# A change to a kernel

A Trainium2 kernel in Tile. Each change is traced through the code before it is run; then its result is given, and at the end why.

## The inputs

From the reference program:

~~~python
D_MODEL = 1024
BATCH = 1
SEQ = 512
DEPTH = 2
DEC_BATCH = 8
DEC_SEQ = 1
PAST_LEN = 2048
PAGE_SIZE = 128
N_A_LAYERS = DEPTH // 2
N_B_LAYERS = DEPTH - N_A_LAYERS
HEAD_DIM = 64
N_HEADS = D_MODEL // HEAD_DIM
N_KV_HEADS = 4
GROUP = N_HEADS // N_KV_HEADS
ROT_DIM = HEAD_DIM // 4
ROPE_THETA = 500000.0
WINDOW = 128
BLOCK = 128
CONV_WIDTH = 3
FFN_HIDDEN = -(-8 * D_MODEL // (3 * 256)) * 256
PLE_DIM = 256
RMS_EPS = 1e-6
NEG_INF = -1e30
kernel_name = "yoco_shortconv_swa_sink_decoder_step"
_drawn_inputs = setup_inputs
def setup_inputs(seed: int = 0) -> dict:
    key = jax.random.key(seed)
    ks = iter(jax.random.split(key, 40))
    f32 = jnp.float32
    def nrm(shape, scale):
        return jax.random.normal(next(ks), shape, f32) * scale
    w_buf = min(WINDOW, PAST_LEN)
    qw = N_HEADS * HEAD_DIM
    kvw = N_KV_HEADS * HEAD_DIM
    return {
        "x_prompt": nrm((BATCH, SEQ, D_MODEL), 1.0),
        "x_sample": nrm((DEC_BATCH, DEC_SEQ, D_MODEL), 1.0),
        "state_conv": nrm((N_A_LAYERS, DEC_BATCH, CONV_WIDTH - 1, D_MODEL), 1.0),
        "cache_k_win": nrm((DEC_BATCH, w_buf, N_KV_HEADS, HEAD_DIM), 1.0),
        "cache_v_win": nrm((DEC_BATCH, w_buf, N_KV_HEADS, HEAD_DIM), 1.0),
        "p_prompt": nrm((DEPTH, BATCH, SEQ, PLE_DIM), 1.0),
        "p_sample": nrm((DEPTH, DEC_BATCH, DEC_SEQ, PLE_DIM), 1.0),
        "norm_mix_g": 1.0 + nrm((DEPTH, D_MODEL), 0.02),
        "norm_ffn_g": 1.0 + nrm((DEPTH, D_MODEL), 0.02),
        "norm_ple_g": 1.0 + nrm((DEPTH, D_MODEL), 0.02),
        "kv_norm_g": 1.0 + nrm((D_MODEL,), 0.02),
        "final_norm_g": 1.0 + nrm((D_MODEL,), 0.02),
        "conv_w_in": nrm((N_A_LAYERS, D_MODEL, 3 * D_MODEL), D_MODEL ** -0.5),
        "conv_w": nrm((N_A_LAYERS, CONV_WIDTH, D_MODEL), CONV_WIDTH ** -0.5),
        "conv_w_out": nrm((N_A_LAYERS, D_MODEL, D_MODEL), D_MODEL ** -0.5),
        "w_k": nrm((D_MODEL, kvw), D_MODEL ** -0.5),
        "w_v": nrm((D_MODEL, kvw), D_MODEL ** -0.5),
        "w_q": nrm((N_B_LAYERS, D_MODEL, qw), D_MODEL ** -0.5),
        "sinks": nrm((N_B_LAYERS, N_HEADS), 0.5),
        "w_o": nrm((N_B_LAYERS, qw, D_MODEL), qw ** -0.5),
        "ffn_w_gate": nrm((DEPTH, D_MODEL, FFN_HIDDEN), D_MODEL ** -0.5),
        "ffn_w_up": nrm((DEPTH, D_MODEL, FFN_HIDDEN), D_MODEL ** -0.5),
        "ffn_w_down": nrm((DEPTH, FFN_HIDDEN, D_MODEL), FFN_HIDDEN ** -0.5),
        "ple_w_proj": nrm((DEPTH, PLE_DIM, D_MODEL), PLE_DIM ** -0.5),
        "ple_w_gate": nrm((DEPTH, D_MODEL, D_MODEL), D_MODEL ** -0.5),
    }
def setup_inputs(seed=0):
    import zlib
    import numpy as np
    out = dict(_drawn_inputs(seed))
    spreads = {}
    factors = {'norm_ffn_g': 3.933,
     'norm_ple_g': 64.0,
     'kv_norm_g': 8.374,
     'final_norm_g': 7.779,
     'sinks': 24.807}
    for name, (base, spread) in spreads.items():
        noise = np.random.default_rng([zlib.crc32(name.encode()), seed]).standard_normal(out[name].shape)
        drawn = base * np.exp(spread * noise) if base else spread * noise
        out[name] = __import__('jax').numpy.asarray(drawn.astype(out[name].dtype))
    for name, factor in factors.items():
        out[name] = (out[name] * factor).astype(out[name].dtype)
    return out
~~~

## The kernel

This version passes the check below.

~~~python
from contextlib import ExitStack
import numpy as np
import concourse.bacc as bacc
import concourse.bass as bass
import concourse.tile as tile
from concourse import mybir
from concourse.bass_utils import run_bass_kernel_spmd
F32 = mybir.dt.float32
F32R = mybir.dt.float32r
I32 = mybir.dt.int32
BF16 = mybir.dt.bfloat16
AF = mybir.ActivationFunctionType
ALU = mybir.AluOpType
AX = mybir.AxisListType
D = 1024
S = 512
NB = 8
T = S + NB
TH = T // 2
KD = D // 128
FF = 2816
MF = FF // 128
PLE = 256
KP = PLE // 128
HD = 64
NH = 16
NKV = 4
GR = NH // NKV
WIN = 128
PAST = 2048
ROT = 16
THETA = 500000.0
EPS = 1e-6
NEG = -1e30
WARM = 9
MID = 7
AHEAD = 7
FILL = ((1, 3, 1, 9), (1, 0, 0, 0), (0, 2, 2, 1), (0, 1, 0, 1),
        (1, 2, 4, 1), (0, 2, 0, 6), (2, 0, 0, 1), (9, 0, 0, 6),
        (2, 5, 4, 0), (6, 0, 1, 3), (0, 0, 1, 3), (0, 1, 1, 2),
        (0, 1, 0, 1), (0, 2, 2, 3), (1, 0, 0, 2), (1, 0, 0, 1),
        (0, 4, 0, 2), (7, 1, 4, 8),)
SAMPLE_AT = (12, 42)
N_MIX0, N_FFN0, N_PLE0, N_KV, N_MIX1, N_FFN1, N_PLE1, N_FIN = range(8)
def _program(nc, a, o):
    with tile.TileContext(nc) as tc, ExitStack() as ctx:
        cp = ctx.enter_context(tc.tile_pool(name="const", bufs=1))
        ap = ctx.enter_context(tc.tile_pool(name="acts", bufs=1))
        tp = ctx.enter_context(tc.tile_pool(name="temps", bufs=6))
        sp = ctx.enter_context(tc.tile_pool(name="small", bufs=4))
        wr = ctx.enter_context(tc.tile_pool(name="wraw", bufs=3))
        wp = ctx.enter_context(tc.tile_pool(name="wpair", bufs=4))
        pp = ctx.enter_context(tc.tile_pool(name="ps2", bufs=1, space=bass.MemoryType.PSUM))
        pq = ctx.enter_context(tc.tile_pool(name="ps1", bufs=1, space=bass.MemoryType.PSUM))
        V, A, G, TE = nc.vector, nc.scalar, nc.gpsimd, nc.tensor
        def const(name, shape):
            t = cp.tile(shape, F32, tag=name, name=name)
            nc.sync.dma_start(t, a[name])
            return t
        def temp(name, dt=F32, shape=None):
            return tp.tile(shape or [128, T], dt, tag="t", name=name)
        banks = {"tags": "ABC", "i": 0}
        def ps2(name):
            tags = banks["tags"]
            banks["i"] += 1
            return pp.tile([128, 2, 512], F32, tag=tags[banks["i"] % len(tags)], name=name)
        def ps1(name, shape=None):
            return pq.tile(shape or [128, 512], F32, tag="b", bufs=1, name=name)
        def halves(t):
            return t.rearrange("p (a c) -> p a c", a=2)
        def slot(tag, shape, dt, name):
            return ap.tile(shape, dt, tag=tag, name=name)
        warm = sp.tile([128, 1], F32, tag="warm", bufs=1, name="warm")
        G.memset(warm, 0.0)
        A.copy(warm, warm)
        def preload(func, after):
            t = sp.tile([128, 1], F32, tag="pre", name=f"pre{func.name}")
            A.activation(t, after[:, :1], func, scale=0.0)
        zero = slot("E0", [128, 512], BF16, "zero")
        G.memset(zero, 0.0)
        pw = ps1("warmup")
        for _ in range(WARM):
            TE.matmul(pw, zero[:, :128], zero, start=True, stop=True)
        h = [cp.tile([128, T], F32, tag=f"h{k}", name=f"h{k}") for k in range(KD)]
        nc.sync.dma_start(h[0], a["xT"][:, 0, :])
        gains = cp.tile([128, 8, KD], F32, tag="gains", name="gains")
        A.dma_start(gains, a["gains"])
        ones = cp.tile([128, 128], F32, tag="ones", name="ones")
        G.memset(ones, 1.0 / D)
        unit = cp.tile([128, 1], F32, tag="unit", name="unit")
        G.memset(unit, 1.0)
        g8 = cp.tile([128, KD], F32, tag="g8", name="g8")
        V.tensor_scalar(g8, gains[:, N_MIX1, :], HD ** -0.5, None, ALU.mult)
        def gain(n, k):
            return g8[:, k:k + 1] if n == N_MIX1 else gains[:, n, k:k + 1]
        def xpair(i, name):
            t = slot(f"X{i}", [128, 2, T], F32R, name)
            return t[:, 0, :], t[:, 1, :]
        DTAGS = ["E2", "E3", "E4", "E5", "E0", "E1"] + [f"D{i}" for i in range(3, 11)]
        def dpairs(n, first, name):
            out, i = [], first
            while len(out) < n:
                tag = DTAGS[i]
                i += 1
                w = 1 if tag[0] == "E" else 2
                t = slot(tag, [128, w, 2, T], F32R, f"{name}{tag}")
                out += [(t[:, q, 0, :], t[:, q, 1, :]) for q in range(w)]
            return out[:n]
        def split_to(pair, src):
            A.copy(pair[0], src)
            V.tensor_tensor(pair[1], src, pair[0].bitcast(F32), ALU.subtract)
        def prep(pair, n, k):
            A.mul(pair[0], h[k], gain(n, k))
            V.scalar_tensor_tensor(pair[1], h[k], gain(n, k), pair[0].bitcast(F32), ALU.mult, ALU.subtract)
        def wsplit(w, name, step=8, dst=None):
            kt = w.shape[1]
            res = []
            for k0 in range(0, kt, step):
                n = min(step, kt - k0)
                raw = wr.tile([128, 8, 128], F32, tag="raw", name=f"{name}r{k0}")
                nc.sync.dma_start(raw[:, :n], w[:, k0:k0 + n, :])
                for q0 in range(0, n, 4):
                    q = min(4, n - q0)
                    if dst is None:
                        pr = wp.tile([128, 2, 4, 128], F32R, tag="pair", name=f"{name}p{k0 + q0}")
                    else:
                        pr = dst[:, :, k0 + q0:k0 + q0 + q]
                    A.copy(pr[:, 0, :q], raw[:, q0:q0 + q])
                    V.tensor_tensor(pr[:, 1, :q], raw[:, q0:q0 + q], pr[:, 0, :q].bitcast(F32), ALU.subtract)
                    res += [(pr[:, 0, i, :], pr[:, 1, i, :]) for i in range(q)]
            return res
        def dense_k(ps, ws, xs, k):
            (wh, wl), (xh, xl) = ws[k], xs[k]
            for i, (l, r) in enumerate(((wh, xh), (wh, xl), (wl, xh))):
                for c in range(2):
                    TE.matmul(ps[:, c, :TH], l, r[:, c * TH:(c + 1) * TH],
                              start=(k == 0 and i == 0), stop=(k == len(ws) - 1 and i == 2))
        def dense(w, xs, name, mid=None, ws=None):
            ps = ps2(name)
            ws = ws or wsplit(w, name)
            for k in range(len(ws)):
                if mid and k in mid:
                    mid[k]()
                dense_k(ps, ws, xs, k)
            return ps[:, :, :TH]
        def to_sbuf(ps, name):
            t = temp(name)
            A.copy(halves(t), ps)
            return halves(t)
        def products(ps, ws, xs, cols, mid=None):
            n = len(ws)
            for k in range(n):
                if mid and k in mid:
                    mid[k]()
                (wh, wl), (xh, xl) = ws[k], xs[k]
                for i, (l, r) in enumerate(((wh, xh), (wh, xl), (wl, xh))):
                    TE.matmul(ps, l, r[:, cols], start=(k == 0 and i == 0), stop=(k == n - 1 and i == 2))
        class Norm:
            def __init__(self, name, cols=slice(0, T)):
                self.name, self.cols, self.n, self.sq = name, cols, 0, None
                self.w = cols.stop - cols.start
                self.acc = cp.tile([128, T], F32, tag="acc" if cols.start or self.w == T else "r2", name=f"acc{name}")
            def add(self, k, last=False):
                x, acc = h[k][:, self.cols], self.acc[:, :self.w]
                if last:
                    self.sq = temp(f"sq{self.name}{k}")[:, :self.w]
                    A.activation(self.sq, x, AF.Square)
                elif self.n == 0:
                    A.activation(acc, x, AF.Square)
                else:
                    sq = temp(f"sq{self.name}{k}")[:, :self.w]
                    A.activation(sq, x, AF.Square)
                    V.tensor_tensor(acc, acc, sq, ALU.add)
                self.n += 1
            def newton(self, x, yi, y, e):
                with tc.high_priority():
                    self.newton_(x, yi, y, e)
            def newton_(self, x, yi, y, e):
                V.tensor_scalar(yi, x.bitcast(I32), 1, None, ALU.logical_shift_right)
                V.tensor_scalar(y.bitcast(I32), yi, -1.0, 1597463007.0, ALU.mult, ALU.add)
                for _ in range(3):
                    V.scalar_tensor_tensor(e, y, -0.5, y, ALU.mult, ALU.mult)
                    V.tensor_tensor(e, e, x, ALU.mult)
                    V.scalar_tensor_tensor(y, e, 1.5, y, ALU.add, ALU.mult)
            def finish(self):
                nm_ = self.name
                x, yi, e = temp(f"x{nm_}"), temp(f"yi{nm_}", I32), temp(f"e{nm_}")
                self.r = cp.tile([128, T], F32, tag="r", name=f"r{nm_}")
                for c, tag in enumerate("ob"):
                    cols = slice(c * TH, (c + 1) * TH)
                    ms = pq.tile([128, 512], F32, tag=tag, name=f"ms{nm_}{c}")[:, :TH]
                    TE.matmul(ms, ones, self.acc[:, cols], start=True, stop=True)
                    V.tensor_scalar(x[:, cols], ms, EPS, None, ALU.add)
                self.newton(x, yi, self.r, e)
            def start(self):
                nm_, w = self.name, self.w
                q, at = (104, range(0, T, 104)) if w == T else (88, (0, 86, 172))
                nq = len(at)
                ms = ps1(f"ms{nm_}", [128, 16])
                for c, t0 in enumerate(at):
                    TE.matmul(ms[:q, c:c + 1], self.acc[:, t0:t0 + q], ones[:, :1], start=True, stop=self.sq is None)
                    if self.sq is not None:
                        TE.matmul(ms[:q, c:c + 1], self.sq[:, t0:t0 + q], ones[:, :1], start=False, stop=True)
                x, yi, y, e = (sp.tile([128, 8], d, tag=f"n{i}", bufs=1, name=f"n{i}{nm_}")[:q, :nq]
                               for i, d in enumerate((F32, I32, F32, F32)))
                V.tensor_scalar(x, ms[:q, :nq], EPS, None, ALU.add)
                self.newton(x, yi, y, e)
                self.yr = yr = sp.tile([128, 2, 8], F32R, tag="nr", bufs=1, name=f"nr{nm_}")
                V.tensor_copy(yr[:q, 0, :nq], y)
                V.tensor_tensor(yr[:q, 1, :nq], y, yr[:q, 0, :nq].bitcast(F32), ALU.subtract)
                self.at, self.q = at, q
            def spread(self):
                nm_, w, yr, at, q = self.name, self.w, self.yr, self.at, self.q
                nq = len(at)
                if w == T:
                    self.r = cp.tile([128, T], F32, tag="r", name=f"r{nm_}")
                for lo, hi, tag in ((0, min(nq, 4), "o"), (4, nq, "b")):
                    if hi <= lo:
                        continue
                    ps = pq.tile([128, 512], F32, tag=tag, name=f"rb{nm_}{lo}")
                    for c in range(lo, hi):
                        t0 = at[c] - at[lo]
                        for i in range(2):
                            TE.matmul(ps[:, t0:t0 + q], yr[:q, i, c:c + 1].broadcast_to([q, 128]), identr[:q, :q],
                                      start=(i == 0), stop=(i == 1))
                    if w == T:
                        A.copy(self.r[:, lo * q:hi * q], ps[:, :(hi - lo) * q])
                    else:
                        self.r = ps[:, :w]
        def resid(m, ps, norm, nid, pair):
            V.tensor_tensor(halves(h[m]), halves(h[m]), ps, ALU.add)
            after(m, norm, nid, pair)
        def after(m, norm, nids, pairs):
            norm.add(m)
            for nid, pr in zip(nids, pairs):
                prep(pr[m], nid, m)
        cx = [xpair(k, f"cx{k}") for k in range(KD)]
        w00 = wsplit(a["w_in"][0], "w00", 4)
        prep(cx[0], N_MIX0, 0)
        for k in range(1, KD):
            nc.sync.dma_start(h[k], a["xT"][:, k, :])
        for k in range(1, KD):
            prep(cx[k], N_MIX0, k)
        w01 = wsplit(a["w_in"][1], "w01")
        nm = Norm("c")
        sq = [temp(f"sqg{q}") for q in range(2)]
        for q in range(5):
            A.activation(sq[min(q, 1)], h[q], AF.Square)
            if q:
                G.tensor_tensor(sq[0], sq[0], sq[1], ALU.add)
        for k in range(5, KD):
            nm.add(k)
        V.tensor_tensor(nm.acc, nm.acc, sq[0], ALU.add)
        ident = const("ident", [128, 128])
        identr = cp.tile([128, 128], F32R, tag="identr", name="identr")
        A.copy(identr, ident)
        convw = const("convw", [128, 3, KD])
        cstate = const("cstate", [128, KD, 2, NB])
        tabc = const("tabc", [128, T])
        tabs = const("tabs", [128, T])
        mask = const("mask", [128, 2 * WIN])
        sinkb = const("sinkb", [128, NH])
        sinkr = const("sinkr", [64, 2])
        nsink = cp.tile([128, NH], F32, tag="nsink", name="nsink")
        V.tensor_scalar(nsink, sinkb, -1.0, None, ALU.mult)
        cs = cp.tile([128, KD, 2 + 2 * NB], F32, tag="cs", name="cs")
        G.tensor_copy(cs[:, :, 2 + NB:], cstate[:, :, 1, :])
        yx = dpairs(KD, 0, "y")
        for j in range(KD):
            pc = dense(a["w_in"][3 * j], cx, f"pc{j}", ws=w00 if j == 0 else None)
            px_ = dense(a["w_in"][3 * j + 1], cx, f"px{j}", {MID: nm.finish} if j == 0 else None, w01 if j == 0 else None)
            if j == 0:
                r = nm.r
                r2 = cp.tile([128, T], F32, tag="r2", name="r2")
                V.tensor_tensor(r2, r, r, ALU.mult)
            u = temp(f"u{j}")
            if j == 0:
                A.copy(halves(u), pc)
                V.tensor_tensor(halves(u), px_, halves(u), ALU.mult)
                V.tensor_tensor(u, u, r2, ALU.mult)
            else:
                V.tensor_tensor(halves(u), px_, halves(r2), ALU.mult)
                V.tensor_tensor(halves(u), pc, halves(u), ALU.mult)
            w = [convw[:, q, j:j + 1] for q in range(3)]
            c = temp(f"c{j}")
            A.mul(c, u, w[2])
            V.scalar_tensor_tensor(c[:, 1:S], u[:, 0:S - 1], w[1], c[:, 1:S], ALU.mult, ALU.add)
            V.scalar_tensor_tensor(c[:, 2:S], u[:, 0:S - 2], w[0], c[:, 2:S], ALU.mult, ALU.add)
            V.scalar_tensor_tensor(c[:, S:], cstate[:, j, 1, :], w[1], c[:, S:], ALU.mult, ALU.add)
            V.scalar_tensor_tensor(c[:, S:], cstate[:, j, 0, :], w[0], c[:, S:], ALU.mult, ALU.add)
            G.tensor_copy(cs[:, j, :2 + NB], u[:, S - 2:])
            V.tensor_tensor(c, c, r, ALU.mult)
            pb = dense(a["w_in"][3 * j + 2], cx, f"pb{j}")
            if j == 0:
                b0 = temp("b0")
                A.copy(halves(b0), pb)
                V.tensor_tensor(c, b0, c, ALU.mult)
            else:
                V.tensor_tensor(halves(c), pb, halves(c), ALU.mult)
            split_to(yx[j], c)
        nc.sync.dma_start(o["cs"], cs)
        def ffn(i, fx, nf):
            dp = slot("DP", [128, KP, 2, T], F32R, f"p{i}")
            pe = [(dp[:, q, 0, :], dp[:, q, 1, :]) for q in range(KP)]
            hid = dpairs(MF, 0, f"hid{i}")
            for m in range(MF):
                pg = dense(a["w_gate"][i, m], fx, f"g{i}{m}", {MID: nf.finish} if m == 0 else None)
                t = temp(f"tg{i}{m}")
                V.tensor_tensor(halves(t), pg, halves(nf.r), ALU.mult)
                A.activation(t, t, AF.Silu)
                pu = dense(a["w_up"][i, m], fx, f"u{i}{m}")
                u = temp(f"tu{i}{m}")
                V.tensor_tensor(halves(u), pu, halves(nf.r), ALU.mult)
                V.tensor_tensor(u, t, u, ALU.mult)
                split_to(hid[m], u)
            for q in range(KP):
                pt = temp(f"pt{i}{q}")
                nc.sync.dma_start(pt, a["pT"][i, :, q, :])
                split_to(pe[q], pt)
            px = [xpair(k, f"px{i}{k}") for k in range(KD)]
            nq = Norm(f"q{i}")
            for m in range(KD):
                if m == 2:
                    preload(AF.Sigmoid, h[0])
                pd = dense(a["w_down"][i, m], hid, f"d{i}{m}")
                resid(m, pd, nq, ((N_PLE0, N_PLE1)[i],), (px,))
            return px, pe, nq
        fx = [xpair(k, f"fx0{k}") for k in range(KD)]
        nf = Norm("f0")
        for m in range(KD):
            if m == 2:
                preload(AF.Silu, h[0])
            po = dense(a["w_out"][m], yx, f"po{m}")
            resid(m, po, nf, (N_FFN0,), (fx,))
        px, pe, nq = ffn(0, fx, nf)
        kx, mx = dpairs(KD, 0, "kx"), dpairs(KD, 7, "mx")
        nk = Norm("k")
        pg = {}
        for i in range(KD + 1):
            if i < KD:
                pg[i] = dense(a["w_pgate"][0, i], px, f"pg0{i}", {MID: nq.finish} if i == 0 else None)
                if i == 0:
                    pg[i] = to_sbuf(pg[i], "pg00s")
            m = i - 1
            if m < 0:
                continue
            t = temp(f"tq0{m}")
            V.tensor_tensor(halves(t), pg[m], halves(nq.r), ALU.mult)
            A.activation(t, t, AF.Sigmoid)
            pj = dense(a["w_proj"][0, m], pe, f"pj0{m}")
            V.tensor_tensor(halves(t), pj, halves(t), ALU.mult)
            V.tensor_tensor(h[m], h[m], t, ALU.add)
            after(m, nk, (N_KV,), (kx,))
        dp = slot("DP", [128, 2, T], F32, "rope")
        cr, sr = dp[:, 0, :], dp[:, 1, :]
        shuf = list(range(8, 16)) + list(range(0, 8)) + list(range(16, 32))
        ksm = cp.tile([128, 2, NB], F32, tag="ksm", name="ksm")
        vsm = cp.tile([128, 2, NB], F32, tag="vsm", name="vsm")
        qsm = cp.tile([128, 8, NB], F32, tag="qsm", name="qsm")
        def rope(ps, name, t=None, E=G):
            q = temp(f"{name}a")
            V.stream_shuffle(halves(q), ps, shuf)
            E.tensor_tensor(q, q, sr, ALU.mult)
            t = temp(f"{name}b") if t is None else t
            V.tensor_tensor(halves(t), ps, halves(cr), ALU.mult)
            E.tensor_tensor(t, t, q, ALU.add)
            return t
        def rows(e):
            return slice(e * HD, (e + 1) * HD)
        def ksplit(p, tiles, t):
            for e in range(2):
                hi, lo = tiles[e]
                for d in (e, 1 - e):
                    A.copy(hi[rows(d)], t[rows(e)])
                for d in (e, 1 - e):
                    V.tensor_tensor(lo[rows(d)], t[rows(e)], hi[rows(e)].bitcast(F32), ALU.subtract)
            return tiles
        kt32, pks = [], []
        for p in range(2):
            pk = dense(a["w_k"][p], kx, f"k{p}", {6: (nk.start, nk.spread)[p]})
            pks.append(to_sbuf(pk, f"k{p}s"))
        r = nk.r
        for p, pk in enumerate(pks):
            if p == 0:
                V.tensor_tensor(cr, tabc, r, ALU.mult)
                V.tensor_tensor(sr, tabs, r, ALU.mult)
            t = rope(pk, f"k{p}", cp.tile([128, T], F32, tag="k32", name="k32") if p else None)
            nc.sync.dma_start(o["kw"][:, p, :], t[:, S - WIN:])
            G.tensor_copy(ksm[:, p, :], t[:, S:])
            kt32.append(t)
        for k in range(KD):
            prep(mx[k], N_MIX1, k)
        vt = []
        preload(AF.Exp, kt32[0])
        for p in range(2):
            pv = dense(a["w_v"][p], kx, f"v{p}")
            t = cp.tile([128, T], F32, tag="r2", name="vt1") if p else temp("vt0")
            V.tensor_tensor(halves(t), pv, halves(r), ALU.mult)
            nc.sync.dma_start(o["vw"][:, p, :], t[:, S - WIN:])
            G.tensor_copy(vsm[:, p, :], t[:, S:])
            vt.append(t)
        def vsplit(p, tag):
            vv = slot(tag, [128, 2, 4, 3, HD], F32R, f"vv{p}")
            G.memset(vv[:, :, :, 1, :].bitcast(F32), 0.0)
            ps = ps2(f"vps{p}")[:, 0].rearrange("p (n e d) -> p n e d", n=4, e=2)
            for n in range(4):
                TE.transpose(ps[:, n].rearrange("p e d -> p (e d)"), vt[p][:, n * 128:(n + 1) * 128], ident)
            A.copy(vv[:, 0, :, 0::2, :], ps)
            V.tensor_tensor(vv[:, 1, :, 0::2, :], ps, vv[:, 0, :, 0::2, :].bitcast(F32), ALU.subtract)
            return vv.rearrange("p x n e d -> p x n (e d)")
        vv0 = vsplit(0, "D9")
        t = slot("D8", [128, 2, 2, T], F32R, "kk0")
        kk0 = ksplit(0, [[t[:, e, i] for i in range(2)] for e in range(2)], kt32[0])
        qx = [None] * 8
        def qrope(t_, ps):
            t = rope(ps, f"q{t_}", E=V if t_ in (2, 3) else G)
            G.tensor_copy(qsm[:, t_, :], t[:, S:])
            return t
        def qsplit(t_, t):
            qx[t_] = q2 = slot(f"X{t_}", [128, 2, T], F32R, f"q{t_}")
            for e in range(2):
                A.copy(q2[rows(e), e], t[rows(e)])
            for e in range(2):
                V.tensor_tensor(q2[rows(1 - e), e], t[rows(e)], q2[rows(e), e].bitcast(F32), ALU.subtract)
        class Attn:
            def __init__(self, p, kt, vv, oh, ol):
                self.p, self.kt, self.vv, self.oh, self.ol = p, kt, vv, oh, ol
                self.P, self.PT, self.sums, self.po = {}, {}, {}, None
            def score(self, u):
                p, (n, e) = self.p, divmod(u, 2)
                nk_ = 1 if n == 0 else 2
                kc = slice(max(n - 1, 0) * 128, (n + 1) * 128)
                w = nk_ * 128
                nm_ = f"{p}{n}{e}"
                ps = pp.tile([128, 4, 256], F32, tag="C", name=f"s{nm_}")
                for j in range(4):
                    for i in range(2):
                        TE.matmul(ps[:, j, :w], qx[4 * p + j][:, e, n * 128:(n + 1) * 128], self.kt[e][i][:, kc],
                                  start=(i == 0), stop=(i == 1))
                P = self.P[u] = slot(f"E{e}", [128, 4, 256], F32, f"P{nm_}")
                mxs = sp.tile([128, 4], F32, tag="mxs", name=f"mxs{nm_}")
                for j in range(4):
                    V.tensor_tensor_reduce(P[:, j, :w], ps[:, j, :w], mask[:, 256 - w:], 1.0, -3e38,
                                           ALU.add, ALU.max, mxs[:, j:j + 1])
                sk = sinkb[:, 8 * p + 4 * e:8 * p + 4 * e + 4]
                nmx = sp.tile([128, 4], F32, tag="nmx", name=f"nmx{nm_}")
                V.scalar_tensor_tensor(nmx, mxs, -1.0, nsink[:, 8 * p + 4 * e:8 * p + 4 * e + 4], ALU.mult, ALU.min)
                es = sp.tile([128, 4], F32, tag="es", name=f"es{nm_}")
                V.tensor_tensor(es, sk, nmx, ALU.add)
                self.sums[u] = sp.tile([128, 4], F32, tag="sm", name=f"sm{nm_}"), es, nmx, w
            def exps(self, u):
                P, (sm, es, nmx, w) = self.P[u], self.sums[u]
                for j in range(4):
                    A.activation(P[:, j, :w], P[:, j, :w], AF.Exp, bias=nmx[:, j:j + 1], accum_out=sm[:, j:j + 1])
                A.activation(es, es, AF.Exp)
            def norm(self, u):
                P, (sm, es, _, w) = self.P[u], self.sums.pop(u)
                V.tensor_tensor(sm, sm, es, ALU.add)
                V.reciprocal(sm, sm)
                for j in range(4):
                    if j < 2:
                        A.mul(P[:, j, :w], P[:, j, :w], sm[:, j:j + 1])
                    else:
                        G.tensor_scalar(P[:, j, :w], P[:, j, :w], sm[:, j:j + 1], 1.0, ALU.mult, ALU.mult)
            def turn(self, u, c):
                nm_ = f"{self.p}{u}{c}"
                if c == 0:
                    self.PT[u] = [slot(f"E{2 + 2 * (u % 2) + i}", [128, 2, 512], F32R, f"PT{nm_}{i}") for i in range(2)]
                hi, lo = (t[:, c] for t in self.PT[u])
                pt = ps1(f"pt{nm_}")
                for j in range(4):
                    TE.transpose(pt[:, j * 128:(j + 1) * 128], self.P[u][:, j, c * 128:(c + 1) * 128], ident)
                A.copy(hi, pt)
                V.tensor_tensor(lo, pt, hi.bitcast(F32), ALU.subtract)
            def value(self, u):
                n, e = divmod(u, 2)
                nk_ = 1 if n == 0 else 2
                if e == 0:
                    self.po = pq.tile([128, 512], F32, tag="o", bufs=1, name=f"av{self.p}{n}")
                po, PT = self.po, self.PT.pop(u)
                for c in range(nk_):
                    b = n - nk_ + 1 + c
                    for i, (x, y) in enumerate(((0, 0), (0, 1), (1, 0))):
                        TE.matmul(po, self.vv[:, x, b, e * HD:e * HD + 128], PT[y][:, c],
                                  start=(e == 0 and c == 0 and i == 0), stop=(e == 1 and c == nk_ - 1 and i == 2))
                if e == 1:
                    po = po.rearrange("p (j c) -> p j c", j=4)
                    c = slice(n * 128, (n + 1) * 128)
                    A.copy(self.oh[:, :, c], po)
                    V.tensor_tensor(self.ol[:, :, c], po, self.oh[:, :, c].bitcast(F32), ALU.subtract)
        def otiles(p, th, tl):
            return slot(th, [128, 4, T], F32R, f"oh{p}"), slot(tl, [128, 4, T], F32R, f"ol{p}")
        def sample(p, ks_tag, vc_tag, oh, ol):
            ks = slot(ks_tag, [128, NB, WIN + 2], F32, f"ks{p}")
            nc.sync.dma_start(ks[:, :, :WIN], a["kc"][:, p])
            G.tensor_copy(ks[:, :, WIN], ksm[:, p, :])
            vc = slot(vc_tag, [128, NB, 128], F32, f"vc{p}")
            nc.sync.dma_start(vc, a["vc"][:, :, p * 128:(p + 1) * 128])
            nc.sync.dma_start(o["kc"][:, p], ks[:, :, 1:WIN + 1])
            nc.sync.dma_start(o["vc"][:, :, p * 128:(p + 1) * 128], vc[1:])
            sq, own, st, sov = (sp.tile([128, NB, 8], F32, tag=f"s{n}", bufs=1, name=f"s{n}{p}")
                                for n in ("sq", "own", "st", "sov"))
            G.memset(sq, 0.0)
            for e in range(2):
                G.tensor_copy(sq[rows(e), :, 4 * e:4 * e + 4], qsm[rows(e), 4 * p:4 * p + 4, :].rearrange("p j b -> p b j"))
            G.tensor_tensor(own, sq, ksm[:, p, :].unsqueeze(2).broadcast_to([128, NB, 8]), ALU.mult)
            yield
            pse = ps2(f"pse{p}")
            psx, pst = pse[:64, 0, :WIN + 1], pse[:, 0, 256:320]
            pt, pn, pot = (pse[:, 1, 64 * i:64 * i + 64] for i in range(3))
            def flat(t):
                return t.rearrange("p b c -> p (b c)")
            def blocks(t):
                return t.rearrange("p (b c) -> p b c", b=NB)
            for b in range(NB):
                TE.matmul(pst[:, 8 * b:8 * b + 8], ks[:, b, :WIN], sq[:, b], start=True, stop=True)
            TE.matmul(psx[:, WIN:], flat(own), unit, start=True, stop=True)
            V.tensor_copy(flat(st), pst)
            yield
            TE.transpose(psx[:, :WIN], flat(st), ident)
            mxs, nmx, es, sm = (sp.tile([64, 1], F32, tag=f"s{n}", bufs=1, name=f"s{n}{p}")
                                for n in ("mx", "nm", "es", "sm"))
            sk = sinkr[:64, p:p + 1]
            V.tensor_reduce(mxs, psx, AX.X, ALU.max)
            V.tensor_tensor(mxs, mxs, sk, ALU.max)
            V.tensor_scalar(nmx, mxs, -1.0, None, ALU.mult)
            A.activation(es, sk, AF.Exp, bias=nmx)
            P = temp(f"sP{p}")[:64, :WIN + 1]
            A.activation(P, psx, AF.Exp, bias=nmx, accum_out=sm)
            yield
            V.tensor_tensor(sm, sm, es, ALU.add)
            V.reciprocal(sm, sm)
            V.tensor_scalar(P, P, sm, None, ALU.mult)
            yield
            TE.transpose(pt, P[:, :WIN], ident[:64, :64])
            TE.matmul(pn, P[:, WIN:].broadcast_to([64, 128]), ident[:64, :64], start=True, stop=True)
            V.tensor_copy(flat(st), pt)
            V.tensor_tensor(sov, blocks(pn), vsm[:, p, :].unsqueeze(2).broadcast_to([128, NB, 8]), ALU.mult)
            yield
            for b in range(NB):
                TE.matmul(pot[:, 8 * b:8 * b + 8], vc[:, b], st[:, b], start=True, stop=True)
            V.tensor_tensor(sov, sov, blocks(pot), ALU.add)
            for e in range(2):
                rw = rows(e)
                src = sov[rw, :, 4 * e:4 * e + 4].rearrange("p b j -> p j b")
                A.copy(oh[rw, :, S:], src)
                V.tensor_tensor(ol[rw, :, S:], src, oh[rw, :, S:].bitcast(F32), ALU.subtract)
        def steps(tiles):
            def load(i):
                w, _, name = tiles[i][:3]
                raw = wr.tile([128, 8, 128], F32, tag="raw", name=f"{name}r")
                nc.sync.dma_start(raw[:, :w.shape[1]], w)
                return raw[:, :w.shape[1]]
            def cast(raw, k, name):
                pr = wp.tile([128, 2, 4, 128], F32R, tag="pair", name=f"{name}p{k}")
                A.copy(pr[:, 0], raw[:, k:k + 4])
                V.tensor_tensor(pr[:, 1], raw[:, k:k + 4], pr[:, 0].bitcast(F32), ALU.subtract)
                return [(pr[:, 0, i, :], pr[:, 1, i, :]) for i in range(4)]
            n = len(tiles)
            raws = [load(0), load(1)]
            ws = [p for k in range(0, raws[0].shape[1], 4) for p in cast(raws[0], k, tiles[0][2])]
            yield
            for i, (_, xs, name, done) in enumerate(tiles):
                ps, cur, ws = ps2(name), ws, []
                if i + 2 < n:
                    raws.append(load(i + 2))
                for k in range(len(cur)):
                    dense_k(ps, cur, xs, k)
                    if i + 1 < n and k in (1, 3) and 4 * (k // 2) < raws[i + 1].shape[1]:
                        ws += cast(raws[i + 1], 4 * (k // 2), tiles[i + 1][2])
                    if k == len(cur) - 1:
                        done(ps[:, :, :TH])
                    yield
        def wo_tile(p, m, oh, ol, done):
            return a["w_o"][m, :, 4 * p:4 * p + 4], [(oh[:, j], ol[:, j]) for j in range(4)], f"o{p}{m}", done
        for t_ in range(4):
            if t_ == 2:
                kk1 = ksplit(1, [[cp.tile([128, T], F32R, tag=g, name=f"kk1{g}") for g in gs]
                                 for gs in (("tabc", "tabs"), ("acc", "r"))], kt32[1])
            qsplit(t_, qrope(t_, dense(a["w_q"][t_], mx, f"q{t_}")))
        banks["tags"] = "AB"
        o0 = otiles(0, "D3", "D10")
        pending = []
        def later(n, fn, *args):
            pending.append([n, fn, args])
        def q_done(t_):
            return lambda ps: later(0, lambda: later(6, qsplit, t_, qrope(t_, ps)))
        def add_h(m):
            return lambda ps: later(1, V.tensor_tensor, halves(h[m]), halves(h[m]), ps, ALU.add)
        gen = steps([(a["w_q"][t_], mx, f"q{t_}", q_done(t_)) for t_ in range(4, 8)]
                    + [wo_tile(0, m, *o0, add_h(m)) for m in range(KD)])
        next(gen)
        left = 4 * KD
        def run_pending(every=False):
            for job in pending:
                job[0] -= 1
            while pending and (every or pending[0][0] <= 0):
                _, fn, args = pending.pop(0)
                fn(*args)
        def pump(n):
            nonlocal left
            for _ in range(min(n, left)):
                run_pending()
                next(gen, None)
            left -= min(n, left)
        att = [Attn(0, kk0, vv0, *o0), None]
        samples = [sample(0, "X6", "X7", *o0), None]
        event = 0
        def tick(u, i):
            nonlocal event
            pump(FILL[u + 1][i])
            p = samples[1] is not None
            if event >= SAMPLE_AT[p]:
                next(samples[p], None)
            event += 1
        def each(what, u, *args):
            if 0 <= u < 16:
                getattr(att[u // 8], what)(u % 8, *args)
        pump(AHEAD)
        each("score", 0)
        tick(-1, 0)
        each("exps", 0)
        each("score", 1)
        tick(-1, 1)
        each("norm", 0)
        for u in range(17):
            if u == 6:
                pump(left)
                run_pending(True)
                att[1] = Attn(1, kk1, vsplit(1, "D5"), None, None)
            each("turn", u, 0)
            tick(u, 0)
            each("value", u - 1)
            if u == 8:
                for _ in samples[0]:
                    pass
                o1 = att[1].oh, att[1].ol = otiles(1, "D8", "D9")
                samples[1] = sample(1, "D6", "D7", *o1)
                left = 4 * KD
            each("exps", u + 1)
            each("norm", u + 1)
            tick(u, 1)
            if u % 8 > 1:
                each("turn", u, 1)
            tick(u, 2)
            each("score", u + 2)
            tick(u, 3)
        pump(left)
        for _ in samples[1]:
            pass
        run_pending(True)
        fx = [xpair(k, f"fx1{k}") for k in range(KD)]
        nf = Norm("f1")
        for _ in steps([wo_tile(1, m, *o1, lambda ps, m=m: resid(m, ps, nf, (N_FFN1,), (fx,))) for m in range(KD)]):
            pass
        preload(AF.Silu, h[0])
        banks["tags"] = "ABC"
        px, pe, nq = ffn(1, fx, nf)
        wj, wg = [], []
        def load_last(m):
            if m % 2 == 0:
                t = slot(DTAGS[m // 2], [128, 2, 2, KP, 128], F32R, f"wj{m}")
                for q in range(2):
                    wsplit(a["w_proj"][1, m + q], f"wj{m + q}", dst=t[:, q])
                    wj.append([(t[:, q, 0, k], t[:, q, 1, k]) for k in range(KP)])
            if m < 2:
                wg.append(wsplit(a["w_pgate"][1, m], f"wg{m}"))
            else:
                t = slot(f"D{1 + m}", [128, 2, KD, 128], F32R, f"wg{m}")
                wg.append([(t[:, 0, k], t[:, 1, k]) for k in range(KD)])
                wsplit(a["w_pgate"][1, m], f"wg{m}", dst=t)
        def out_y(ny):
            for k in range(0, KD, 2):
                t = temp(f"y{k}{ny.name}", shape=[128, 2, TH])
                for q in range(2):
                    V.scalar_tensor_tensor(t[:, q], h[k + q][:, ny.cols], gain(N_FIN, k + q), ny.r, ALU.mult, ALU.mult)
                nc.sync.dma_start(o["y"][:, k:k + 2, ny.cols], t)
        def last(c, mid):
            cols = slice(c * TH, (c + 1) * TH)
            ny = Norm(f"y{c}", cols)
            gate, lag = {}, 2 - c
            for i in range(KD + lag):
                if i < KD:
                    if c == 0:
                        for m in range(i + (i > 0), min(i + 2, KD)):
                            load_last(m)
                    pg = ps2(f"pg1{i}{c}")[:, 0, :TH]
                    products(pg, wg[i], px, cols, mid.get(i))
                    gate[i] = t = temp(f"tq1{i}{c}")[:, :TH]
                    if c == 0 and i < 2:
                        A.copy(t, pg)
                        pg = t
                    for j in (i,) if c or i > 1 else range(2 * i):
                        V.tensor_tensor(gate[j], gate[j] if j < 2 and not c else pg, nq.r[:, cols], ALU.mult)
                        A.activation(gate[j], gate[j], AF.Sigmoid)
                m = i - lag
                if m < 0:
                    continue
                t = gate.pop(m)
                pj = ps2(f"pj1{m}{c}")[:, 0, :TH]
                products(pj, wj[m], pe, cols)
                V.tensor_tensor(t, pj, t, ALU.mult)
                V.tensor_tensor(h[m][:, cols], h[m][:, cols], t, ALU.add)
                ny.add(m, m == KD - 1)
            return ny
        ny0 = last(0, {0: {MID: nq.start}, 1: {MID: nq.spread}})
        ny1 = last(1, {1: {4: ny0.start}, 2: {4: ny0.spread}, 4: {4: lambda: out_y(ny0)}})
        ny1.start()
        ny1.spread()
        out_y(ny1)
_OUTS = {
    "y": (128, KD, T),
    "cs": (128, KD, 2 + 2 * NB),
    "kw": (128, 2, WIN + NB),
    "vw": (128, 2, WIN + NB),
    "kc": (128, 2, NB, WIN),
    "vc": (WIN - 1, NB, 256),
}
def _wtiles(w):
    kin, kout = w.shape[-2:]
    w = w.reshape(w.shape[:-2] + (kin // 128, 128, kout // 128, 128))
    n = w.ndim - 4
    return w.transpose(tuple(range(n)) + (n + 2, n + 1, n, n + 3))
def _fmajor(x):
    t, f = x.shape
    return x.reshape(t, f // 128, 128).transpose(2, 1, 0)
def _tables():
    half = ROT // 2
    inv = np.power(np.float64(THETA), -np.arange(half, dtype=np.float64) / half).astype(np.float32)
    pos = np.concatenate([np.arange(S), np.full(NB, PAST)]).astype(np.float32)
    ang = (pos[:, None] * inv[None, :]).astype(np.float64)
    cos, sin = np.cos(ang).astype(np.float32).T, np.sin(ang).astype(np.float32).T
    c = np.ones((128, T), np.float32)
    s = np.zeros((128, T), np.float32)
    for b in (0, HD):
        c[b:b + half], c[b + half:b + ROT] = cos, cos
        s[b:b + half], s[b + half:b + ROT] = -sin, sin
    q = np.arange(WIN)[:, None]
    k = np.arange(2 * WIN)[None, :]
    ok = (q + WIN - k >= 0) & (q + WIN - k <= WIN)
    return c, s, np.where(ok, 0.0, NEG).astype(np.float32)
def _layout(i):
    i = {k: np.asarray(v) for k, v in i.items()}
    r = {}
    r["xT"] = _fmajor(np.concatenate([i["x_prompt"][0], i["x_sample"][:, 0]], 0))
    r["pT"] = np.stack([_fmajor(np.concatenate([i["p_prompt"][l, 0], i["p_sample"][l, :, 0]], 0)) for l in range(2)])
    w_in = i["conv_w_in"][0].reshape(D, 3, KD, 128)[:, [1, 2, 0]]
    r["w_in"] = _wtiles(w_in.transpose(0, 2, 1, 3).reshape(D, 3 * D))
    r["w_out"] = _wtiles(i["conv_w_out"][0])
    r["w_gate"] = _wtiles(i["ffn_w_gate"])
    r["w_up"] = _wtiles(i["ffn_w_up"])
    r["w_down"] = _wtiles(i["ffn_w_down"])
    r["w_pgate"] = _wtiles(i["ple_w_gate"])
    r["w_proj"] = _wtiles(i["ple_w_proj"])
    r["w_k"] = _wtiles(i["w_k"])
    r["w_v"] = _wtiles(i["w_v"])
    wq = i["w_q"][0].reshape(D, 2, 2, GR, HD).transpose(0, 1, 3, 2, 4).reshape(D, D)
    r["w_q"] = _wtiles(wq)
    wo = i["w_o"][0].reshape(2, 2, GR, HD, D).transpose(0, 2, 1, 3, 4).reshape(D, D)
    r["w_o"] = _wtiles(wo)
    g = np.stack([i["norm_mix_g"][0], i["norm_ffn_g"][0], i["norm_ple_g"][0], i["kv_norm_g"],
                  i["norm_mix_g"][1], i["norm_ffn_g"][1], i["norm_ple_g"][1], i["final_norm_g"]])
    r["gains"] = g.reshape(8, KD, 128).transpose(2, 0, 1)
    r["convw"] = i["conv_w"][0].reshape(3, KD, 128).transpose(2, 0, 1)
    r["cstate"] = i["state_conv"][0].reshape(NB, 2, KD, 128).transpose(3, 2, 1, 0)
    r["kc"] = i["cache_k_win"].reshape(NB, WIN, 2, 128).transpose(3, 2, 0, 1)
    r["vc"] = i["cache_v_win"].reshape(NB, WIN, 256).transpose(1, 0, 2)
    r["sinkb"] = np.broadcast_to(i["sinks"][0], (128, NH))
    r["sinkr"] = np.tile(i["sinks"][0].reshape(2, 8).T, (NB, 1))
    r["ident"] = np.eye(128, dtype=np.float32)
    r["tabc"], r["tabs"], r["mask"] = _tables()
    return {k: np.ascontiguousarray(v) for k, v in r.items()}
def kernel(**inputs):
    arrays = _layout(inputs)
    nc = bacc.Bacc("TRN2", target_bir_lowering=False, num_devices=1)
    a = {k: nc.dram_tensor(f"in_{k}", v.shape, mybir.dt.from_np(v.dtype), kind="ExternalInput").ap()
         for k, v in arrays.items()}
    o = {k: nc.dram_tensor(f"out_{k}", s, F32, kind="ExternalOutput").ap() for k, s in _OUTS.items()}
    _program(nc, a, o)
    res = run_bass_kernel_spmd(nc, [{f"in_{k}": v for k, v in arrays.items()}], core_ids=[0]).results[0]
    res = {k: np.asarray(res[f"out_{k}"]) for k in _OUTS}
    y = res["y"].transpose(2, 1, 0).reshape(T, D)
    cs = res["cs"].transpose(2, 1, 0).reshape(2 + 2 * NB, D)
    kw = res["kw"].transpose(2, 1, 0).reshape(WIN + NB, NKV, HD)
    vw = res["vw"].transpose(2, 1, 0).reshape(WIN + NB, NKV, HD)
    ksw = res["kc"].transpose(2, 3, 1, 0).reshape(NB, WIN, NKV, HD)
    vsw = np.concatenate([res["vc"].transpose(1, 0, 2).reshape(NB, WIN - 1, NKV, HD), vw[WIN:][:, None]], 1)
    c = np.ascontiguousarray
    return (c(y[:S][None]), c(y[S:][:, None]), c(cs[:2][None, None]),
            c(np.stack([cs[2 + NB:], cs[2:2 + NB]], 1)[None]),
            c(kw[:WIN][None]), c(vw[:WIN][None]), c(ksw), c(vsw))
~~~

## The check

Each version is built for the chip and then run in the instruction-level simulator with its race detector on. The run must end, and the outputs must be finite and agree with the reference within bounds. A version can fail by a data race, a semaphore race, a deadlock, NaN or inf, wrong values, a read of memory that it has not written, or a refusal by the build. The simulator fills memory that was never written with NaN and refuses most reads of bytes that still belong to an earlier tile. Tile gives a tile its slot at its first write; tiles of one tag take their slots in the order in which the code first writes them, while other ready work may be reordered; a deadlock over slots is found when the kernel is built.

## Change 1, to the kernel above

~~~diff
--- before.py
+++ after.py
@@ -48,8 +48,8 @@
         ap = ctx.enter_context(tc.tile_pool(name="acts", bufs=1))
         tp = ctx.enter_context(tc.tile_pool(name="temps", bufs=6))
         sp = ctx.enter_context(tc.tile_pool(name="small", bufs=4))
-        wr = ctx.enter_context(tc.tile_pool(name="wraw", bufs=3))
-        wp = ctx.enter_context(tc.tile_pool(name="wpair", bufs=4))
+        wr = ctx.enter_context(tc.tile_pool(name="wraw", bufs=4))
+        wp = ctx.enter_context(tc.tile_pool(name="wpair", bufs=3))
         pp = ctx.enter_context(tc.tile_pool(name="ps2", bufs=1, space=bass.MemoryType.PSUM))
         pq = ctx.enter_context(tc.tile_pool(name="ps1", bufs=1, space=bass.MemoryType.PSUM))
         V, A, G, TE = nc.vector, nc.scalar, nc.gpsimd, nc.tensor
@@ -112,6 +112,19 @@
         def prep(pair, n, k):
             A.mul(pair[0], h[k], gain(n, k))
             V.scalar_tensor_tensor(pair[1], h[k], gain(n, k), pair[0].bitcast(F32), ALU.mult, ALU.subtract)
+        def wsplit_acc(w, name):
+            raw = wr.tile([128, 8, 128], F32, tag="raw", name=f"{name}r")
+            nc.sync.dma_start(raw, w)
+            res = []
+            for k0 in range(0, 8, 4):
+                hi = wp.tile([128, 4, 128], F32R, tag="pair", name=f"{name}p{k0}")
+                neg = temp(f"{name}n{k0}", F32R, [128, 4, 128])
+                A.copy(hi, raw[:, k0:k0 + 4])
+                A.mul(neg, raw[:, k0:k0 + 4], -1.0)
+                G.dma_start(out=raw[:, k0:k0 + 4], in_=neg.bitcast(F32), accum_op=ALU.add)
+                lo = raw[:, k0:k0 + 4].bitcast(F32R)
+                res += [(hi[:, i, :], lo[:, i, :]) for i in range(4)]
+            return res
         def wsplit(w, name, step=8, dst=None):
             kt = w.shape[1]
             res = []
@@ -304,7 +317,8 @@
             pe = [(dp[:, q, 0, :], dp[:, q, 1, :]) for q in range(KP)]
             hid = dpairs(MF, 0, f"hid{i}")
             for m in range(MF):
-                pg = dense(a["w_gate"][i, m], fx, f"g{i}{m}", {MID: nf.finish} if m == 0 else None)
+                pg = dense(a["w_gate"][i, m], fx, f"g{i}{m}", {MID: nf.finish} if m == 0 else None,
+                           wsplit_acc(a["w_gate"][i, m], f"g{i}{m}"))
                 t = temp(f"tg{i}{m}")
                 V.tensor_tensor(halves(t), pg, halves(nf.r), ALU.mult)
                 A.activation(t, t, AF.Silu)
~~~

### Trace

1. The diff, hunk by hunk.
   - Pool `wraw` goes from 3 to 4 slots and pool `wpair` from 4 to 3. This touches tags `raw` and `pair`, and every user of `wsplit`, `steps` and `load_last`.
   - New `wsplit_acc(w, name)`: one `raw` tile, two `pair` tiles of shape [128, 4, 128], two `t` temporaries, and two accumulating DMAs on `G` into `raw`. It returns `hi` from `pair` and `lo` from `raw`.
   - In `ffn`, each gate tile (22 per layer, `w.shape[1]` = 8) uses `wsplit_acc` and passes the result as `ws`. `dense` takes that list through `ws or wsplit(...)`.

2. Space. A `raw` slot is 8·128·4 = 4096 bytes per partition. A `pair` slot is 2·4·128·4 = 4096 bytes, its maximum over the tag, since `hi` needs only 2048. One slot more and one slot fewer cancel. `neg` is 4·128·4 = 2048 bytes, and the tag `t` already holds 520·4 = 2080. The total is unchanged.

3. Arithmetic of the new split. `A.copy(hi, raw)` rounds w to float32r, `A.mul(neg, raw, -1.0)` gives the same rounding with the sign flipped, and the DMA adds it to raw: w − hi. That is the low part that the old `V.tensor_tensor(..., ALU.subtract)` formed. The values agree up to the rounding of a small remainder to float32r, which matters only at second order.

4. Is the DMA legal? The Trainium skill's DMA page ties accumulate to the SWDGE, issued from GpSimd, and `G.dma_start` is that. Both sides are float32 after `neg.bitcast(F32)`, so nothing is cast. Source and destination are in SBUF, each destination element is named once, and the two halves `[:, 0:4]` and `[:, 4:8]` are disjoint.

5. Does anything touch raw between the accumulate's read and its write? The same page warns that nothing holds those bytes. The earlier accesses are the load on `nc.sync` and the two ScalarE reads of the same slice. Both are tracked accesses of the tile `raw`, so the accumulate waits for them. The matmuls read `lo`, a view of the same tile, after the DMA completes. The other half's copy reads other bytes. No unordered pair appears.

6. Is float32r from a float32 tile accepted by the matmul? `lo = raw[:, k0:k0 + 4].bitcast(F32R)` is last written by a float32 DMA rather than by an instruction with a float32r output. The Trainium skill does not say whether the build insists on a rounded producer. This stays open as a possible refusal.

7. Slots in `ffn`. Gate tile m takes one `raw` and two `pair` tiles, and then the up tile takes one `raw` and two `pair` tiles. A third slot receives the first up half, and the second up half waits for the gate's k = 0..3 matmuls, which need only the gate's first pair. `w_down` has 22 k tiles, thus six pairs: pair 3 waits for the matmuls on pair 0. Those matmuls depend on nothing later. This stream moves.

8. Slots at the start. `w00` takes pairs 0 and 1, `w01` takes pairs 2 and 3, all four before the first dense call. Pair 3 must wait for `pc0` matmuls k = 0..3. They need `cx[0..3]`, whose preps do not depend on `w01`. Other ready work may run ahead, so pair 0 is released and pair 3 gets its slot.

9. Slots in `steps`. The current tile holds two pairs. At k = 1 the cast for the next tile takes the third slot. At k = 3 the cast comes after `dense_k(ps, cur, xs, 3)`, so the first current pair has had its last reader and its slot can be reused. For `w_o` tiles with four k there is one pair each. Three slots suffice.

10. Slots in `load_last`. For m < 2 the code is `wg.append(wsplit(a["w_pgate"][1, m], f"wg{m}"))` with no `dst`, so each takes two `pair` tiles. In `last(0, ...)` at i = 0, `for m in range(i + (i > 0), min(i + 2, KD))` gives m = 0 and 1. The tiles are `wg0p0`, `wg0p4`, `wg1p0`, `wg1p4`: four of tag `pair`. From m = 2 on, tiles go to tags D3 and up and take no `pair` slot; `w_proj` always has a `dst`.

11. When is one of the four released? `products(pg, wg[i], px, cols, ...)` reads `wg[0]` at i = 0 in `last(0)` and once more at i = 0 in `last(1)`. So `wg0p0` has its last reader in `last(1)`. The same holds for `wg0p4` and `wg1p0`. With three slots these three fill the pool, and `wg1p4` waits for a release from `last(1)`. With four slots all four lived together.

12. Can the `last(1)` matmuls on `wg[0]` run ahead? The products of `last(0)` i = 1 for k = 4..7 need `wg1p4`, so PSUM tile `pg110` stays incomplete and holds its bank pair. Number the `ps2` tiles of the closing phase: pg10=0, pg11=1, pg12=2, pj0=3, and so on, 16 tiles in `last(0)`. The first tile of `last(1)` is number 16. The tags rotate over three, and 16 mod 3 = 1 mod 3, so it has the tag of `pg110`. Each of those tags has one slot (`bufs=1`), and tiles of one tag are first written in code order. Tile 16 thus needs `pg110` finished and released.

13. The circle: `wg1p4` waits for the release of `wg0p0`; that waits for the `last(1)` i = 0 matmuls; their PSUM tile waits for `pg110`; and `pg110` waits for `wg1p4`. `pg110` cannot be released early, because its reader `A.copy(t, pg)` needs all eight k. Reordering opens no exit.

14. Weighing. The cycle of step 13 exists on every schedule, and a slot deadlock is found when the kernel is built. The float32r producer of step 6 is only a possible refusal. The accumulate itself appears ordered and numerically sound. The expected first failure is a deadlock over the `pair` tag in the closing phase.

Verdict before the run: it deadlocks (chance of passing: 3 in 100).

### Result

The version deadlocked.

~~~text
DeadlockException: Deadlock detected!
Tile wg1p4_13613 (needed by I-13614, InstTensorCopy from kernel.py::141) is waiting for a slot of tag 'pair' of pool 'wpair' (bufs=3); all of that tag's slots are held by wg0p0_13602, wg0p4_13605, wg1p0_13610.
Tile pg130_13791 (needed by I-13792, InstMatmult from kernel.py::170) is waiting for a slot of tag 'A' of pool 'ps2' (bufs=1); all of that tag's slots are held by pg110_13684.
Tile pj110_13819 (needed by I-13820, InstMatmult from kernel.py::170) is waiting for a slot of tag 'B' of pool 'ps2' (bufs=1); all of that tag's slots are held by pg120_13737.
Tile pj130_13922 (needed by I-13923, InstMatmult from kernel.py::170) is waiting for a slot of tag 'C' of pool 'ps2' (bufs=1); all of that tag's slots are held by pg140_13838.
If the tiles on a line above must be live at the same time, raise bufs= for their tag or give some of them another tag.
  line 793, in kernel: _program(nc, a, o)
  line 46, in _program: with tile.TileContext(nc) as tc, ExitStack() as ctx:
~~~

## Trying a fix

Steps 10 to 13 found this fault: `wg0p0`, `wg0p4` and `wg1p0` fill the three `pair` slots, so `wg1p4` waits and `pg110` stays open. The run's first PSUM waiter is `pg130`, in `last(0)` already. `wg1` must leave tag `pair`; D9 is unused there, whereas a fourth slot costs space.

~~~diff
--- before.py
+++ after.py
@@ -678,8 +678,8 @@
                     wsplit(a["w_proj"][1, m + q], f"wj{m + q}", dst=t[:, q])
                     wj.append([(t[:, q, 0, k], t[:, q, 1, k]) for k in range(KP)])
-            if m < 2:
+            if m < 1:
                 wg.append(wsplit(a["w_pgate"][1, m], f"wg{m}"))
             else:
-                t = slot(f"D{1 + m}", [128, 2, KD, 128], F32R, f"wg{m}")
+                t = slot(f"D{2 + m}", [128, 2, KD, 128], F32R, f"wg{m}")
                 wg.append([(t[:, 0, k], t[:, 1, k]) for k in range(KD)])
                 wsplit(a["w_pgate"][1, m], f"wg{m}", dst=t)
~~~

Only `wg0` keeps `pair` slots, two of three, while `wg1` to `wg7` use D3 to D9. Each holds 8192 bytes in an existing 8320-byte slot, so space does not grow. They wait only for `w_down` matmuls on `hid`, which depend on nothing later. The open risk is what the deadlock hid: the float32 accumulate read as float32r, and its ordering. Both look sound, so a pass is more likely than not. Chance of passing: 76 in 100.

The patched version was refused by the build.

~~~text
DOES NOT COMPILE: [INTERNAL_ERROR] [NCC_INLA001] Unhandled exception with message: === BIR verification failed ===
Reason: Instruction output is consumed by FP32r matmult I-2245 but is not rounded to FP32r
Instruction: I-2229
Opcode: DMACopy
Instruction Source: (DMACopy: I-2229)Source Kernel "kernel:"File "kernel.py",line 117
Output index: 0
Argument AP:
Access Pattern: [[1024,128],[1,1024]]
Offset: 0
Memory Location: {g00r_2228}@SB<0,210144>(128x4096)#Internal DebugInfo: <g00r_2228||[128, 8, 128]>
[cut]
~~~

### A second try, on top of the first

The slot deadlock is gone, and the refusal left open in step 6 now shows. The message names I-2229, a DMACopy at line 117 whose output of 1024 elements per partition in `g00r` feeds the FP32r matmult I-2245 without being rounded. Counted from the diff, line 117 is `nc.sync.dma_start(raw, w)`: the accumulating DMAs write 512 elements each. The change set this off with `lo = raw[:, k0:k0 + 4].bitcast(F32R)`, which makes `raw` itself a matmul operand; a bitcast rounds nothing. The rest of the message is cut, so whether the accumulates would be named too is not shown. A repair has to give the matmuls a tile that only rounding writes fill. Rounding in place would leave the named load as a writer of the same tile. The unused half of each `pair` slot suits, filled by `V.tensor_copy` after the accumulate.

~~~diff
--- before.py
+++ after.py
@@ -118,10 +118,11 @@
             res = []
             for k0 in range(0, 8, 4):
-                hi = wp.tile([128, 4, 128], F32R, tag="pair", name=f"{name}p{k0}")
+                pr = wp.tile([128, 2, 4, 128], F32R, tag="pair", name=f"{name}p{k0}")
+                hi, lo = pr[:, 0], pr[:, 1]
                 neg = temp(f"{name}n{k0}", F32R, [128, 4, 128])
                 A.copy(hi, raw[:, k0:k0 + 4])
                 A.mul(neg, raw[:, k0:k0 + 4], -1.0)
                 G.dma_start(out=raw[:, k0:k0 + 4], in_=neg.bitcast(F32), accum_op=ALU.add)
-                lo = raw[:, k0:k0 + 4].bitcast(F32R)
+                V.tensor_copy(lo, raw[:, k0:k0 + 4])
                 res += [(hi[:, i, :], lo[:, i, :]) for i in range(4)]
             return res
~~~

Both matmul operands of the gate tiles now come from ScalarE and VectorE writes with float32r outputs, and `raw` feeds no matmul. The `pair` slot was already 4096 bytes, so space and slot counts stay, and `raw` is released once its copies have read it. The copy follows the accumulate through Tile's tracking of `raw`. What remains is whether the build and the race detector accept the accumulating DMAs, which neither run has reached with certainty. Chance of passing: 80 in 100.

The patched version passed the check.

The run confirms that both faults are gone for the check; the patched version was not run on a chip. The patch cures both: `wraw` and `wpair` keep the change's slot counts, and the accumulating DMA still forms w − hi. It gives up reading `lo` straight from `raw`: one VectorE copy per half now stands where the kernel before the change had one VectorE subtraction per half, and `lo` lies in the `pair` slot again.

"only rounding writes fill" is too strong. `G.memset(vv[:, :, :, 1, :].bitcast(F32), 0.0)` writes float32 zeros that float32r matmuls read, and that builds.

For the deadlock, a fourth `wpair` slot with `wraw` back at 3 is another place.

## Why change 1 failed

The rule that decides the first fault is the check's: a tile gets its slot at its first write, in code order within a tag. A tile kept in a list for a later pass holds its slot until that pass has read it. Before the change `bufs=4` was exactly the 2 × 2 tiles that the two `wsplit` calls without `dst` keep.

PSUM tags B and C are held too. Likely the readers of their tiles write `t` temporaries whose first writes must follow `A.copy(t, pg)` from the unfinished product.

The second fault's rule is the build's, as its message states it: an output consumed by an FP32r matmul has to be rounded to FP32r. A view with `bitcast` changes the reader's dtype and leaves the float32 load as the writer. Before the change the gate weights came from `A.copy` and `V.tensor_tensor` into a float32r tile, and `raw` fed no matmul.

On a chip. The build stops while the instructions are being ordered, so no program exists and nothing reaches a chip.

The trace in hindsight. The forecast was right. Steps 10 to 13 decided it. Step 12 closes the circle through PSUM tile number 16. That count holds (8 `pg` and 8 `pj` tiles, 16 mod 3 = 1), but the message shows the jam earlier, at number 4, also 1 mod 3. The trace does not mention the held tags B and C.

Step 6 saw the second fault and left it open. The run of the first try turned it into a refusal, although the write that the message names is the float32 load and not the accumulate of that step. The patched version passes with the accumulate in place, which bears out steps 3 to 5 for the check.

To carry over. When a change lowers `bufs` of a weight pool, count for each phase the tiles of that tag kept in a list and read again in a later pass, then follow whether the PSUM tiles between them can be released without the missing one. When it also hands a matmul a float32r view, list every write into the viewed tile and ask of each whether its output is float32r; the float32 memset of zeros in `vv` is a write that builds without it.
